# Vector-engine ordering between the GLU output and the 31-tap depthwise convolution chains of the conformer layer

A Trainium2 kernel in raw Bass, reviewed for correctness before it was run.

## The reference

~~~python
import jax, jax.numpy as jnp
from jax import lax
import numpy as np
D_MODEL = 2048
BATCH = 1
SEQ = 256
DEPTH = 2
CHUNK = 64
N_MIXERS = 2
N_LAYERS_A = (DEPTH + 1) // 2
N_LAYERS_B = DEPTH // 2
CONV_A_WIDTH = 31
CONV_B_WIDTH = 3
D_FF = 4 * D_MODEL
PLE_DIM = 256
EPS = 1e-6
kernel_name = "hybrid_conformer_shortconv_trunk"
def rmsnorm(x, g):
    xf = x.astype(jnp.float32)
    r = lax.rsqrt(jnp.mean(xf * xf, axis=-1, keepdims=True) + EPS)
    return (xf * r).astype(x.dtype) * g
def causal_depthwise_conv(x, w):
    k_width, channels = w.shape
    return lax.conv_general_dilated(
        x, w[:, None, :],
        window_strides=(1,),
        padding=[(k_width - 1, 0)],
        dimension_numbers=("NWC", "WIO", "NWC"),
        feature_group_count=channels)
def conformer_conv_module(u, w_pw1, b_pw1, w_dw, b_dw, g_norm, w_pw2, b_pw2):
    a = jnp.einsum("bsd,de->bse", u, w_pw1) + b_pw1
    val, gate = jnp.split(a, 2, axis=-1)
    v = val * jax.nn.sigmoid(gate)
    v = causal_depthwise_conv(v, w_dw) + b_dw
    v = rmsnorm(v, g_norm)
    v = jax.nn.silu(v)
    return jnp.einsum("bsd,de->bse", v, w_pw2) + b_pw2
def short_gated_conv(u, w_in, w_conv, w_out):
    bcv = jnp.einsum("bsd,de->bse", u, w_in)
    gate_b, gate_c, v = jnp.split(bcv, 3, axis=-1)
    y = gate_b * causal_depthwise_conv(gate_c * v, w_conv)
    return jnp.einsum("bsd,de->bse", y, w_out)
def squared_relu_mlp(u, w1, w2):
    hdn = jnp.square(jax.nn.relu(jnp.einsum("bsd,df->bsf", u, w1)))
    return jnp.einsum("bsf,fd->bsd", hdn, w2)
def per_layer_embedding(h, p_i, g_norm, w_proj, w_gate):
    e = jnp.einsum("bsk,kd->bsd", p_i, w_proj)
    g = jax.nn.sigmoid(jnp.einsum("bsd,de->bse", rmsnorm(h, g_norm), w_gate))
    return g * e
def setup_inputs(seed: int = 0) -> dict:
    key = jax.random.key(seed)
    ks = jax.random.split(key, 24)
    def nrm(k, shape, scale):
        return jax.random.normal(k, shape, jnp.float32) * scale
    def gain(k, shape):
        return 1.0 + 0.05 * jax.random.normal(k, shape, jnp.float32)
    D = D_MODEL
    return {
        "x": nrm(ks[0], (BATCH, SEQ, D), 1.0),
        "p": nrm(ks[1], (DEPTH, BATCH, SEQ, PLE_DIM), 1.0),
        "norm_mix": gain(ks[2], (DEPTH, D)),
        "norm_mlp": gain(ks[3], (DEPTH, D)),
        "norm_ple": gain(ks[4], (DEPTH, D)),
        "cf_w_pw1": nrm(ks[5], (N_LAYERS_A, D, 2 * D), D ** -0.5),
        "cf_b_pw1": nrm(ks[6], (N_LAYERS_A, 2 * D), 0.02),
        "cf_w_dw": nrm(ks[7], (N_LAYERS_A, CONV_A_WIDTH, D), CONV_A_WIDTH ** -0.5),
        "cf_b_dw": nrm(ks[8], (N_LAYERS_A, D), 0.02),
        "cf_norm": gain(ks[9], (N_LAYERS_A, D)),
        "cf_w_pw2": nrm(ks[10], (N_LAYERS_A, D, D), D ** -0.5),
        "cf_b_pw2": nrm(ks[11], (N_LAYERS_A, D), 0.02),
        "sc_w_in": nrm(ks[12], (N_LAYERS_B, D, 3 * D), D ** -0.5),
        "sc_w_conv": nrm(ks[13], (N_LAYERS_B, CONV_B_WIDTH, D), CONV_B_WIDTH ** -0.5),
        "sc_w_out": nrm(ks[14], (N_LAYERS_B, D, D), D ** -0.5),
        "mlp_w1": nrm(ks[15], (DEPTH, D, D_FF), D ** -0.5),
        "mlp_w2": nrm(ks[16], (DEPTH, D_FF, D), D_FF ** -0.5),
        "ple_w_proj": nrm(ks[17], (DEPTH, PLE_DIM, D), PLE_DIM ** -0.5),
        "ple_w_gate": nrm(ks[18], (DEPTH, D, D), D ** -0.5),
        "norm_final": gain(ks[19], (D,)),
    }
def reference(x, p, norm_mix, norm_mlp, norm_ple,
              cf_w_pw1, cf_b_pw1, cf_w_dw, cf_b_dw, cf_norm, cf_w_pw2, cf_b_pw2,
              sc_w_in, sc_w_conv, sc_w_out,
              mlp_w1, mlp_w2, ple_w_proj, ple_w_gate, norm_final):
    h = x
    for i in range(DEPTH):
        j = i // N_MIXERS
        u = rmsnorm(h, norm_mix[i])
        if i % N_MIXERS == 0:
            m = conformer_conv_module(u, cf_w_pw1[j], cf_b_pw1[j], cf_w_dw[j], cf_b_dw[j],
                                      cf_norm[j], cf_w_pw2[j], cf_b_pw2[j])
        else:
            m = short_gated_conv(u, sc_w_in[j], sc_w_conv[j], sc_w_out[j])
        h = h + m
        h = h + squared_relu_mlp(rmsnorm(h, norm_mlp[i]), mlp_w1[i], mlp_w2[i])
        h = h + per_layer_embedding(h, p[i], norm_ple[i], ple_w_proj[i], ple_w_gate[i])
    return rmsnorm(h, norm_final)
_drawn_inputs = setup_inputs
def setup_inputs(seed=0):
    import zlib
    import numpy as np
    out = dict(_drawn_inputs(seed))
    spreads = {}
    factors = {'norm_ple': 6.696, 'cf_b_pw1': 3.682}
    for name, (base, spread) in spreads.items():
        noise = np.random.default_rng([zlib.crc32(name.encode()), seed]).standard_normal(out[name].shape)
        drawn = base * np.exp(spread * noise) if base else spread * noise
        out[name] = __import__('jax').numpy.asarray(drawn.astype(out[name].dtype))
    for name, factor in factors.items():
        out[name] = (out[name] * factor).astype(out[name].dtype)
    return out
~~~

## The kernel before

This version failed with a data race:

~~~text
RaceCondition: Single-core race (core 0)
READ(vpad) without proper synchronization with prior op WRITE(vpad) which is DVE instruction #31, but this READ is only synchronized with DVE instructions through #30.
Prior Instruction I-8991 : DVE TensorScalarPtr wait:S[val_done]>=1 out=[dt.float32@vpad_set+30:[[1144, 128], [1, 256]]] in=[dt.float32@acc_set+1536:[[3072, 128], [1, 256]], dt.float32@vec_rows_set+688:[[720, 128], [16, 1]], dt.float32@work_set:[[2048, 128], [1, 256]]] op0=AluOpType.add reverse0=False op1=AluOpType.mult reverse1=False apply_transpose=False is_tensor_scalar_addr=False is_scalar_tensor_tensor=True is_tensor_tensor_scan=False negate_second_output=False  update:S[glu_done]++1
Current Instruction I-8992 : DVE TensorScalarPtr out=[dt.float32@tp_set:[[1024, 128], [1, 256]]] in=[dt.float32@vpad_set+6:[[1144, 128], [1, 256]], dt.float32@vec_rows_set+96:[[720, 128], [16, 1]]] op0=AluOpType.mult reverse0=False op1=AluOpType.bypass reverse1=False apply_transpose=False is_tensor_scalar_addr=False is_scalar_tensor_tensor=False is_tensor_tensor_scan=False negate_second_output=False  update:S[dve_step]++1
~~~

Parts that the change does not touch are left out, as marked.

~~~python
from contextlib import ExitStack
import concourse.bass as bass
from concourse import mybir
F32 = mybir.dt.float32
F32R = mybir.dt.float32r
ALU = mybir.AluOpType
ACT = mybir.ActivationFunctionType
AX = mybir.AxisListType
P = 128
EPS = 1e-6
NB = 512
KC = 16
HALVES = 8
TILES = 4
BLOCKS = 4
SLOTS = 4
FIELDS = ("b", "a", "T", "x", "o", "t", "xh", "s", "hd")
class Place:
    def __init__(self, n):
        self.b, self.a, self.T, self.x, self.o, self.t, self.xh, self.s, self.hd = (n[f] for f in FIELDS)
    def counts(self):
        return dict(zip(FIELDS, (self.b, self.a, self.T, self.x, self.o, self.t, self.xh, self.s, self.hd)))
# ... lines 23 to 53 left out
def trunk(nc, t_in, out):
    x, p = t_in["x"], t_in["p"]
    _, SEQ, D = x.shape
    DEPTH, _, _, PLE = p.shape
    WA = t_in["cf_w_dw"].shape[1]
    WB = t_in["sc_w_conv"].shape[1]
    assert SEQ == 2 * P and D == KC * P == BLOCKS * NB and DEPTH == 2 and PLE == 2 * P
    GROUPS = t_in["mlp_w1"].shape[2] // D
    PAD = WA - 1
    UNITS = 8
    UC = 2 * P
    CHUNKS = 2 * UNITS
    RPG = P // KC
    ROW_DW, ROW_BDW, ROW_CFN = 0, 4 * RPG, 4 * RPG + 1
    ROW_MIX, ROW_MLP, ROW_PLE, ROW_SC = 4 * RPG + 2, 4 * RPG + 4, 4 * RPG + 6, 5 * RPG
    ROW_BV = ROW_SC + WB
    ROW_BG = ROW_BV + 1
    NROWS = ROW_BG + 1
    ROW_LOADS = 10
    POOL_TAPS = 6
    SHARE = 3 * D // 8
    Q = P // TILES
    staged = nc.dram_tensor("staged", [P, 2 * NB], F32).ap()
# ... lines 77 to 84 left out
    RES = dict(T=1, x=1, o=1, t=1, xh=4, s=1)
    pw2 = place("pw2", RES)
    HID = dict(T=1, x=1, o=1, t=1, xh=1, hd=1)
# ... lines 88 to 104 left out
    NORM_CONV, NORM_MLP, NORM_PLE, NORM_WIN, NORM_FINAL = 1, (2, 5), (3, 6), 4, 7
# ... lines 106 to 108 left out
    with ctx:
        def sb(name, shape, dt=F32):
            return ctx.enter_context(nc.sbuf_tensor(name, shape, dt))
        def sem(name):
            return ctx.enter_context(nc.semaphore(name))
# ... lines 114 to 116 left out
        def early(name, shape):
            return front.enter_context(nc.sbuf_tensor(name, shape, F32))
# ... lines 119 to 123 left out
        X = [(sb("a_hi", [P, KC, 2 * P], F32R), sb("a_lo", [P, KC, 2 * P], F32R))]
# ... lines 125 to 165 left out
        acc = ctx.enter_context(nc.psum_tensor("acc", [P, 6, NB], F32))
        tp = ctx.enter_context(nc.psum_tensor("tp", [P, 4, 2 * P], F32))
# ... lines 168 to 185 left out
        relu_ready, sq_half, biased = sem("relu_ready"), sem("sq_half"), sem("biased")
        gate_done, val_done, sigm_ready, glu_done = (
            sem("gate_done"), sem("val_done"), sem("sigm_ready"), sem("glu_done"))
        conv_done, pt_done, pt_ready = sem("conv_done"), sem("pt_done"), sem("pt_ready")
        hi_ready, lo_ready, half_used = sem("hi_ready"), sem("lo_ready"), sem("half_used")
# ... lines 191 to 306 left out
        def _(pe):
# ... lines 308 to 373 left out
            for n in range(CHUNKS):
                if n >= 3:
                    pe.wait_ge(glu_done, n - 2)
                project(n // 2, n % 2, 0, gate_w, gate_done)
                if n == 0:
# ... lines 379 to 387 left out
            for e in range(HALVES):
                if e == 0:
                    pe.wait_ge(sigm_ready, CHUNKS)
                if e == 1:
                    pe.wait_ge(glu_done, CHUNKS)
                if e == 5:
                    pe.wait_ge(sq_used, CHUNKS)
# ... lines 395 to 436 left out
        def _(act):
# ... lines 438 to 571 left out
            def gate_sigmoid(n):
                act.wait_ge(gate_done, n + 1)
                if n >= 2:
                    act.wait_ge(glu_done, n - 1)
                nc.scalar.activation(sig[:, n % 2, :], acc[:, n % 3, 0:UC], ACT.Sigmoid,
                                     bias=vec[:, n, ROW_BG:ROW_BG + 1]).then_inc(sigm_ready, 1)
            def pool_products(n):
                act.wait_ge(glu_done, n + 1)
                for k in range(POOL_TAPS):
                    t = n * POOL_TAPS + k
# ... lines 582 to 678 left out
            for m in range(2):
                act.wait_ge(m_done, m + 1)
                nc.scalar.activation(zb[:, m, :], acc[:, 2 + m, :], ACT.Sigmoid,
                                     scale=rinv[:, m:m + 1]).then_inc(m_sig, 1)
                nc.scalar.activation(table_t[:, m:m + 1], ident[:, 0:1], ACT.Sqrt)
                act.wait_ge(ss_ready, last.s)
                act.wait_ge(m_res, m + 1)
                nc.scalar.activation((junk, junk2)[m], res[:, m, :], ACT.Square,
                                     accum_out=ss[:, m, BLOCKS - 1:BLOCKS]).then_inc(m_ss, 1)
                act.wait_ge(m_mean, m + 1)
                nc.scalar.activation(root[:, m:m + 1], mean[:, m:m + 1], ACT.Sqrt).then_inc(m_root, 1)
                if m == 0:
                    nc.scalar.activation(table_t[:, 2:3], ident[:, 0:1], ACT.Sigmoid)
                act.wait_ge(m_norm, m + 1)
                nc.scalar.activation(h[:, m, 0:SHARE], h[:, m, 0:SHARE], ACT.Copy,
                                     scale=fin[:, m:m + 1]).then_inc(out_act, 1)
        @block.vector
        def _(dve):
            steps = Steps(dve, dve_step)
            def split_lo(b, e):
                dve.wait_ge(hi_ready, HALVES * b + e + 1)
                nc.vector.tensor_tensor(wlo[:, e % SLOTS, :, :],
                                        raw[:, e // 2, 2 * (e % 2):2 * (e % 2) + 2, :],
                                        whi[:, e % SLOTS, :, :].bitcast(F32),
                                        ALU.subtract).then_inc(lo_ready, 1)
            def product(b, a):
                dve.wait_ge(half_used, HALVES * b + HALVES)
                if not (isinstance(a, int) and a == 0):
                    dve.wait_ge(acc_free, a)
            def pair_half(pair, m):
                return acc[:, bass.ds(2 * pair + m, 1), :]
            def scaled(dst, pair, bias_row=None):
                for m in range(2):
                    if bias_row is None:
                        last = nc.vector.tensor_scalar(dst[:, m:m + 1, :], pair_half(pair, m),
                                                       rinv[:, m:m + 1], None, ALU.mult)
                    else:
                        last = nc.vector.scalar_tensor_tensor(
                            dst[:, m:m + 1, :], pair_half(pair, m), rinv[:, m:m + 1],
                            bias[:, bias_row:bias_row + 1, :], ALU.mult, ALU.add)
                last.then_inc(acc_free, 1)
            def process(r):
                if r.kind in ("hidden", "gate", "gate_last"):
                    return
                product(r.b, r.a)
                both = acc[:, bass.ds(2 * r.pair, 2), :]
                here = h[:, :, cols(r.j)]
                if r.kind == "add":
                    dve.wait_ge(ss_ready, r.s)
                    nc.vector.tensor_tensor(here, both, here, ALU.add).then_inc(acc_free, 1)
                    return
                if r.kind == "pw2":
                    dve.wait_ge(biased, r.j + 1)
                dve.wait_ge(tr_ready, r.T)
                dve.wait_ge(ss_ready, r.s)
                nc.vector.tensor_tensor(res[:, :, :], both, here, ALU.add).then_inc(acc_free, 1)
                dve.wait_ge(acc_free, r.a + 1)
                nc.vector.sem_inc(res_ready, 1)
            def add_bias(r):
                dve.wait_ge(bias2_ready, 16)
                nc.vector.tensor_tensor(h[:, :, cols(r.j)], h[:, :, cols(r.j)],
                                        bias2[:, cols(r.j)].unsqueeze(1).to_broadcast([P, 2, NB]),
                                        ALU.add).then_inc(biased, 1)
            def add_gated(r):
                dve.wait_ge(acc_free, r.a + 1)
                steps.mark(nc.vector.tensor_tensor(zb, zb, emb[:, 0 if r.kind == "gate" else 1, :, cols(r.j)],
                                                   ALU.mult))
                steps.wait()
                dve.wait_ge(tr_ready, r.T)
                dve.wait_ge(ss_ready, r.s)
                nc.vector.tensor_tensor(res[:, :, :], zb, h[:, :, cols(r.j)], ALU.add).then_inc(res_ready, 1)
                if r.kind == "gate_last":
                    dve.wait_ge(res_ready, r.t + 1)
                    nc.vector.tensor_tensor(h[:, :, cols(r.j)], res[:, :, :],
                                            gains[:, cols(r.j)].unsqueeze(1).to_broadcast([P, 2, NB]), ALU.mult)
            turned_blocks = turned.rearrange("p (j k) t -> p j k t", j=TILES)
            res_blocks = res[:, :, :].rearrange("p m (c f j) -> p j (m c) f", j=TILES, c=4)
            def turn(T, t):
                dve.wait_ge(res_ready, t + 1)
                dve.wait_ge(staged_ready, 64 * T)
                nc.vector.transpose(out=turned_blocks, in_=res_blocks).then_inc(tr_ready, 1)
            def turn_hidden(r):
                dve.wait_ge(staged_ready, 64 * r.T)
                dve.wait_ge(sq_half, r.hd + 1)
                nc.vector.transpose(out=turned_blocks[:, :, 0:4, :], in_=res_blocks[:, :, 0:4, :])
                dve.wait_ge(res_ready, r.t + 1)
                nc.vector.transpose(out=turned_blocks[:, :, 4:8, :], in_=res_blocks[:, :, 4:8, :]).then_inc(tr_ready, 1)
            def operand_lo(xh, j, dst, gain=None):
                if gain is None:
                    dve.wait_ge(xhi_ready, xh + 1)
                    last = nc.vector.tensor_tensor(by_halves(dst[1])[:, bass.ds(4 * j, 4), :, :], xt_cols,
                                                   by_halves(dst[0])[:, bass.ds(4 * j, 4), :, :].bitcast(F32),
                                                   ALU.subtract)
                else:
                    for c in range(4):
                        dve.wait_ge(xhi_ready, xh + c + 1)
                        last = nc.vector.scalar_tensor_tensor(
                            by_halves(dst[1])[:, bass.ds(4 * j + c, 1), :, :], xt_cols[:, c:c + 1, :, :],
                            vec[:, bass.ds(4 * j + c, 1), gain],
                            by_halves(dst[0])[:, bass.ds(4 * j + c, 1), :, :].bitcast(F32), ALU.mult, ALU.subtract)
                last.then_inc(operand_ready, 1)
            def inverse_root(n, total, m, y, t):
                nc.vector.tensor_scalar(m, total, 1.0 / D, EPS, ALU.mult, ALU.add).then_inc(mean_ready, 1)
                dve.wait_ge(root_ready, n + 1)
                steps.mark(nc.vector.reciprocal(y, t))
                steps.wait()
                steps.mark(nc.vector.tensor_tensor(t, y, y, ALU.mult))
                steps.wait()
                steps.mark(nc.vector.scalar_tensor_tensor(t, t, -0.5, m, ALU.mult, ALU.mult))
                steps.wait()
                steps.mark(nc.vector.scalar_tensor_tensor(y, t, 1.5, y, ALU.add, ALU.mult))
                steps.wait()
            def norm(n, groups):
                dve.wait_ge(ss_ready, groups)
                steps.mark(nc.vector.tensor_reduce(rinv[:, :], ss[:, :, :], AX.X, ALU.add))
                steps.wait()
                inverse_root(n, rinv[:, :], mean[:, :], rinv[:, :], root[:, :])
            def run(b, before=None, after=None, between=None):
                for e in range(HALVES):
                    if e == 3 and before:
                        before()
                    split_lo(b, e)
                    if between:
                        between(e)
                if after:
                    after()
            def run_behind(b, r, dst, gain=None, new_norm=None):
                def after():
                    if r.transposed:
                        operand_lo(r.xh, r.j, dst, gain)
                def before():
                    process(r)
                    if r.kind == "gate":
                        add_gated(r)
                    if r.kind == "hidden":
                        turn_hidden(r)
                    elif r.transposed:
                        turn(r.T, r.t)
                def between(e):
                    if e == 1 and r.kind == "pw2":
                        add_bias(r)
                    if e == 3 and r.kind == "gate_last":
                        add_gated(r)
                    if e == 6 and new_norm is not None:
                        norm(*new_norm)
                run(b, before, after, between)
            def run_unit(u, dst, gain, prev, prev_dst, prev_gain, new_norm=None):
                run_behind(u.b, Result(prev, BLOCKS - 1), prev_dst, prev_gain,
                           None if new_norm is None else (new_norm, u.s))
                with dve.Fori(1, BLOCKS) as j:
                    steps.loop(j, 1, 1 if u.kind in ("gate", "gate_last") else 0)
                    run_behind(u.b + j, Result(u, j - 1), dst, gain)
                steps.end(BLOCKS)
            def run_mlp(layer, u, prev):
                up, down = mlp[layer]
                hid, gain = X[1 - u], ROW_PLE + layer
                by = distance(up[0], up[1])
                run_unit(up[0], hid, None, prev, X[u], ROW_MLP + layer, NORM_MLP[layer])
                with dve.Fori(0, GROUPS - 1) as g:
                    w2, w1 = down[0].shifted(by, g), up[1].shifted(by, g)
                    run_unit(w2, None, None, up[0].shifted(by, g), hid, None)
                    run_unit(w1, hid, None, w2, None, None)
                run_unit(down[-1], X[u], gain, up[-1], hid, None)
            def x_square(j):
                dve.wait_ge(x_ready[j], 16)
                nc.vector.scalar_tensor_tensor(work[:, j, :], h[:, 1, j * NB:(j + 1) * NB], 1.0,
                                               h[:, 1, j * NB:(j + 1) * NB], ALU.mult, ALU.mult,
                                               accum_out=ss[:, 1, j:j + 1]).then_inc(ss_dve, 1)
            def x_copy(j):
                dve.wait_ge(tp_done, j + 1)
                nc.vector.tensor_copy(xT[:, 4 * j:4 * j + 4, :], x_banks(j)[:, :, :]).then_inc(x_copied_v, 1)
            nc.vector.sem_inc(tr_ready, 1)
            x_square(1)
            x_copy(1)
            x_square(2)
            x_square(3)
            dve.wait_ge(ss_dve, 3)
            dve.wait_ge(ss_act, 5)
            norm(0, BLOCKS)
            dve.wait_ge(const_ready, 3)
            for m in range(2):
                last = nc.vector.tensor_scalar(diag[:, m, :], ident[:, :], rinv[:, m:m + 1], None, ALU.mult)
            last.then_inc(diag_ready, 1)
            x_copy(3)
            dve.wait_ge(spread_done, 1)
            steps.mark(nc.vector.tensor_copy(rb, rinv_banks))
            steps.wait()
            dve.wait_ge(vec_ready, 2)
            dve.wait_ge(x_copied_a, 2)
            dve.wait_ge(x_copied_v, 2)
            for k in range(KC):
                nc.vector.scalar_tensor_tensor(xT[:, k, :], xT[:, k, :], vec[:, k, ROW_MIX:ROW_MIX + 1], rb,
                                               ALU.mult, ALU.mult).then_inc(xs_ready, 1)
            def glu(n):
                dve.wait_ge(sigm_ready, n + 1)
                dve.wait_ge(val_done, n + 1)
                nc.vector.scalar_tensor_tensor(vpad[:, n % 4, PAD:], acc[:, 3 + n % 3, 0:UC],
                                               vec[:, n, ROW_BV:ROW_BV + 1], sig[:, n % 2, :],
                                               ALU.add, ALU.mult).then_inc(glu_done, 1)
            def taps(n):
                for k in range(POOL_TAPS, WA):
                    at, first, last = (k - POOL_TAPS) % 2, k < POOL_TAPS + 2, k >= WA - 2
                    o, src, w = conv_sum[:, n % 2, at, :], vpad[:, n % 4, k:k + 2 * P], vec[:, n, ROW_DW + k:ROW_DW + k + 1]
                    if not first:
                        steps.wait(steps.n - 1)
                    if first:
                        ins = nc.vector.tensor_scalar(o, src, w, None, ALU.mult)
                    elif last:
                        if n >= 2:
                            dve.wait_ge(conv_done, n - 1)
                        end = odd[:, n % 2, :] if at else conv[:, n, :]
                        ins = nc.vector.scalar_tensor_tensor(end, src, w, o, ALU.mult, ALU.add)
                    else:
                        ins = nc.vector.scalar_tensor_tensor(o, src, w, o, ALU.mult, ALU.add)
                    if last:
                        ins.then_inc(taps_done, 1)
                    else:
                        steps.mark(ins)
            dve.wait_ge(pt_ready, 1)
            for n in range(CHUNKS):
                glu(n)
                if n == CHUNKS - 3:
                    nc.vector.sem_inc(lo_ready, HALVES)
                if n == CHUNKS - 1:
                    nc.vector.sem_inc(half_used, HALVES)
                taps(n)
            part, root_b = rb_parts
            split_lo(pw2.b, 0)
            dve.wait_ge(sum_done, 1)
            nc.vector.tensor_scalar(part, ssb, 1.0 / D, EPS, ALU.mult, ALU.add).then_inc(mean_ready, 1)
            dve.wait_ge(root_ready, NORM_CONV + 1)
            steps.mark(nc.vector.reciprocal(rb, root_b))
            steps.wait()
            steps.mark(nc.vector.tensor_tensor(root_b, rb, rb, ALU.mult))
            steps.wait()
            steps.mark(nc.vector.scalar_tensor_tensor(root_b, root_b, -0.5, part, ALU.mult, ALU.mult))
            steps.wait()
            steps.mark(nc.vector.scalar_tensor_tensor(rb, root_b, 1.5, rb, ALU.add, ALU.mult))
            steps.wait()
            def normalise(i):
                dve.wait_ge(conv_done, 2 * i + 2)
                for n in (2 * i, 2 * i + 1):
                    last = nc.vector.scalar_tensor_tensor(conv[:, n, :], conv[:, n, :],
                                                          vec[:, n, ROW_CFN:ROW_CFN + 1], rb,
                                                          ALU.mult, ALU.mult)
                last.then_inc(n_ready, 1)
            def swish(i):
                dve.wait_ge(silu_ready, i + 1)
                g = conv[:, 2 * i:2 * i + 2, :].rearrange("p c n -> p (c n)")
                nc.vector.tensor_tensor(g, g, work[:, i % 4, :], ALU.mult).then_inc(y_full, 1)
            def swish_lo(i):
                dve.wait_ge(xhi_ready, i + 1)
                dve.wait_ge(y_full, i + 1)
                nc.vector.tensor_tensor(X[1][1][:, 2 * i:2 * i + 2, :], conv[:, 2 * i:2 * i + 2, :],
                                        X[1][0][:, 2 * i:2 * i + 2, :].bitcast(F32),
                                        ALU.subtract).then_inc(y_ready, 1)
            normalise(0)
            for i in range(UNITS):
                if i + 1 < UNITS:
                    normalise(i + 1)
                swish(i)
                if i:
                    swish_lo(i - 1)
                if i < UNITS - 1:
                    split_lo(pw2.b, i + 1)
            swish_lo(UNITS - 1)
            with dve.Fori(1, BLOCKS) as j:
                run_behind(pw2.b + j, Result(pw2, j - 1), X[0], ROW_MLP)
            run_mlp(0, 0, pw2)
            run_unit(gate[0], X[1], ROW_MIX + 1, mlp[0][1][-1], X[0], ROW_PLE, NORM_PLE[0])
            def gate_c(a):
                product(a[0], a[1])
                scaled(val, 0)
            def c_times_v(j):
                product(win.b + 3 * j + 1, win.a + 3 * j + 1)
                dve.wait_ge(tr_ready, win.T + 2 * j)
                for m in range(2):
                    last = nc.vector.scalar_tensor_tensor(res[:, m:m + 1, :], pair_half(1, m), rinv[:, m:m + 1],
                                                          val[:, m:m + 1, :], ALU.mult, ALU.mult)
                last.then_inc(acc_free, 1)
                dve.wait_ge(acc_free, win.a + 3 * j + 2)
                nc.vector.sem_inc(res_ready, 1)
                turn(win.T + 2 * j, win.t + 2 * j)
            def gate_b(j):
                product(win.b + 3 * j + 2, win.a + 3 * j + 2)
                dve.wait_ge(tr_ready, win.T + 2 * j + 1)
                scaled(res, 2)
                dve.wait_ge(acc_free, win.a + 3 * j + 3)
                nc.vector.sem_inc(res_ready, 1)
                turn(win.T + 2 * j + 1, win.t + 2 * j + 1)
            def short_taps(j):
                dve.wait_ge(vpad_ready, 32 * j + 32)
                for k in range(WB):
                    if k:
                        steps.wait()
                    for c in range(4):
                        w = vec[:, bass.ds(4 * j + c, 1), ROW_SC + k]
                        src = vpad[:, c:c + 1, PAD - WB + 1 + k:PAD - WB + 1 + k + 2 * P]
                        o = y3[:, c:c + 1, :]
                        if k == 0:
                            ins = nc.vector.tensor_scalar(o, src, w, None, ALU.mult)
                        else:
                            ins = nc.vector.scalar_tensor_tensor(o, src, w, o, ALU.mult, ALU.add)
                        if k == WB - 1 and c == 3:
                            ins.then_inc(conv_dve, 1)
                        else:
                            steps.mark(ins)
            def short_out(j):
                dve.wait_ge(xt_ready, 16 * (win.x + j) + 16)
                dve.wait_ge(conv_dve, j + 1)
                y3_cols = y3.rearrange("p c (m n) -> p c m n", m=2)
                steps.mark(nc.vector.tensor_tensor(y3_cols, xt_cols, y3_cols, ALU.mult))
                steps.wait()
                nc.vector.sem_inc(y3_ready, 1)
                dve.wait_ge(xhi_ready, win.xh + j + 1)
                nc.vector.tensor_tensor(X[0][1][:, bass.ds(4 * j, 4), :], y3,
                                        X[0][0][:, bass.ds(4 * j, 4), :].bitcast(F32),
                                        ALU.subtract).then_inc(y_ready, 1)
            run_behind(win.b, Result(gate[0], BLOCKS - 1), X[1], ROW_MIX + 1, (NORM_WIN, win.s))
            run(win.b + 1, lambda: gate_c((win.b, win.a)))
            run(win.b + 2, lambda: c_times_v(0), lambda: short_taps(0))
            with dve.Fori(1, BLOCKS) as j:
                steps.loop(j, 1, 4 * WB)
                run(win.b + 3 * j, lambda: gate_b(j - 1), lambda: short_out(j - 1))
                run(win.b + 3 * j + 1, lambda: gate_c((win.b + 3 * j, win.a + 3 * j)))
                run(win.b + 3 * j + 2, lambda: c_times_v(j), lambda: short_taps(j))
            steps.end(BLOCKS)
            run(wout.b, lambda: gate_b(BLOCKS - 1), lambda: short_out(BLOCKS - 1))
            with dve.Fori(1, BLOCKS) as j:
                run_behind(wout.b + j, Result(wout, j - 1), X[1], ROW_MLP + 1)
            run_mlp(1, 1, wout)
            g1 = gate[1]
            dve.wait_ge(final_ready, 16)
            run_behind(g1.b, Result(mlp[1][1][-1], BLOCKS - 1), X[1], ROW_PLE + 1, (NORM_PLE[1], g1.s))
            with dve.Fori(1, BLOCKS - 1) as j:
                steps.loop(j, 1, 1)
                run_behind(g1.b + j, Result(g1, j - 1), None)
            steps.end(BLOCKS - 1)
            def late_split_lo(b, e):
                dve.wait_ge(hi_ready, HALVES * b + e)
                nc.vector.tensor_tensor(late_lo[:, e - SLOTS, :, :],
                                        raw[:, e // 2, 2 * (e % 2):2 * (e % 2) + 2, :],
                                        late_hi[:, e - SLOTS, :, :].bitcast(F32),
                                        ALU.subtract).then_inc(lo_ready, 1)
            r = Result(g1, BLOCKS - 2)
            for e in range(SLOTS - 1):
                split_lo(r.b + 1, e)
            for e in range(SLOTS, HALVES):
                late_split_lo(r.b + 1, e)
            dve.wait_ge(hi_ready, HALVES * r.b + 2 * HALVES)
            split_lo(r.b + 1, SLOTS - 1)
            add_gated(r)
            tail = cols(BLOCKS - 1)
            dve.wait_ge(ss_ready, g1.s + BLOCKS - 1)
            for m in range(2):
                total, y, t = mean[:, m:m + 1], fin[:, m:m + 1], fin_t[:, m:m + 1]
                dve.wait_ge(m_sig, m + 1)
                steps.mark(nc.vector.tensor_tensor(zb[:, m, :], zb[:, m, :], emb[:, 1, m, tail], ALU.mult))
                steps.wait()
                nc.vector.tensor_tensor(res[:, m, :], zb[:, m, :], h[:, m, tail], ALU.add).then_inc(m_res, 1)
                dve.wait_ge(m_res, m + 1)
                steps.mark(nc.vector.tensor_tensor(h[:, m, tail], res[:, m, :], gains[:, tail], ALU.mult))
                dve.wait_ge(m_ss, m + 1)
                steps.mark(nc.vector.tensor_reduce(total, ss[:, m, :], AX.X, ALU.add))
                steps.wait()
                nc.vector.tensor_scalar(total, total, 1.0 / D, EPS, ALU.mult, ALU.add).then_inc(m_mean, 1)
                dve.wait_ge(m_root, m + 1)
                steps.mark(nc.vector.reciprocal(y, root[:, m:m + 1]))
                steps.wait()
                steps.mark(nc.vector.tensor_tensor(t, y, y, ALU.mult))
                steps.wait()
                steps.mark(nc.vector.tensor_tensor(t, t, total, ALU.mult))
                steps.wait()
                steps.mark(nc.vector.tensor_scalar(t, t, -0.5, 1.5, ALU.mult, ALU.add))
                steps.wait()
                nc.vector.tensor_tensor(y, y, t, ALU.mult).then_inc(m_norm, 1)
                dve.wait_ge(m_norm, m + 1)
                nc.vector.tensor_scalar(h[:, m, SHARE:], h[:, m, SHARE:], y, None, ALU.mult).then_inc(out_dve, 1)
        @block.gpsimd
        def _(pool):
            nc.gpsimd.memset(ident[:, :], 0.0).then_inc(const_ready, 1)
            nc.gpsimd.memset(vpad[:, :, 0:PAD], 0.0).then_inc(const_ready, 1)
            pool.wait_ge(const_ready, 2)
            nc.gpsimd.affine_select(out=ident[:, :], in_=ident[:, :], compare_op=ALU.not_equal, fill=1.0,
                                    base=0, pattern=[[-1, P]], channel_multiplier=1).then_inc(const_ready, 1)
            nc.gpsimd.memset(ones, 1.0).then_inc(ones_ready, 1)
            pool_steps = Steps(pool, pool_step)
            def add_products(n):
                o = part_sum[:, n % 2, :]
                for i in range(1, POOL_TAPS):
                    t = n * POOL_TAPS + i
                    pool.wait_ge(made_ready, t + 1)
                    if i == 1:
                        nc.gpsimd.tensor_tensor(o, made[:, (t - 1) % 4, :], made[:, t % 4, :], ALU.add
                                                ).then_inc(made_used, 2)
                    else:
                        pool.wait_ge(made_used, t)
                        nc.gpsimd.tensor_tensor(o, made[:, t % 4, :], o, ALU.add).then_inc(made_used, 1)
            def join_taps(n):
                o = part_sum[:, n % 2, :]
                pool.wait_ge(made_used, POOL_TAPS * n + POOL_TAPS)
# ... lines 1080 to 1102 left out
_INS = ["x", "p", "norm_mix", "norm_mlp", "norm_ple", "cf_w_pw1", "cf_b_pw1", "cf_w_dw", "cf_b_dw",
        "cf_norm", "cf_w_pw2", "cf_b_pw2", "sc_w_in", "sc_w_conv", "sc_w_out", "mlp_w1", "mlp_w2",
        "ple_w_proj", "ple_w_gate", "norm_final"]
def kernel(**inputs):
# ... lines 1107 to 1112 left out
    for name in _INS:
        a = _np.ascontiguousarray(inputs[name])
        arrays[f"in_{name}"] = a
        args[name] = nc.dram_tensor(f"in_{name}", a.shape, _mybir.dt.from_np(a.dtype), kind="ExternalInput").ap()
    shape = arrays["in_x"].shape
    out = nc.dram_tensor("out_0", shape, _mybir.dt.float32, kind="ExternalOutput").ap()
# ... lines 1119 to 1122 left out
~~~

## The change

The Vector engine builds each gated chunk in a padded ring buffer and then applies taps 6 to 30 of the depthwise convolution to it, while the first six taps are handled by the Scalar and Pool engines. The taps run as two alternating accumulation chains, so that each instruction waits only for the one two places earlier. The change makes the taps of chunk `n` wait on `glu_done` for that chunk before they read `vpad`. This orders the read after the write on the same engine, which the earlier run reported as unsynchronised.

~~~diff
--- before.py
+++ after.py
@@ -875,8 +875,9 @@
                 nc.vector.scalar_tensor_tensor(vpad[:, n % 4, PAD:], acc[:, 3 + n % 3, 0:UC],
                                                vec[:, n, ROW_BV:ROW_BV + 1], sig[:, n % 2, :],
                                                ALU.add, ALU.mult).then_inc(glu_done, 1)
             def taps(n):
+                dve.wait_ge(glu_done, n + 1)
                 for k in range(POOL_TAPS, WA):
                     at, first, last = (k - POOL_TAPS) % 2, k < POOL_TAPS + 2, k >= WA - 2
                     o, src, w = conv_sum[:, n % 2, at, :], vpad[:, n % 4, k:k + 2 * P], vec[:, n, ROW_DW + k:ROW_DW + k + 1]
                     if not first:
~~~

## The check

The check is the build for the chip, then a run in the instruction-level simulator with its race detector on. The run must end, and the outputs must be finite and agree with the reference within bounds. The ways it can end:

A. it passes
B. a data race: two accesses to the same memory (SBUF, PSUM or DRAM) that nothing orders, a PSUM bank conflict among them
C. a semaphore race: a wait that different increments can meet, or an increment or clear that is not ordered with a wait and can change what the wait sees
D. deadlock or hang: instructions wait on each other for ever, whether the build finds the cycle, the simulator stops, or the run times out
E. NaN or inf turns up in an output or on the way
F. wrong values: finite, but they differ from the reference by more than the check allows
G. a read of memory that was never written or still holds another tile's data, or an access out of bounds
H. the build refuses the kernel: no space, an operand or instruction that the hardware rules do not allow, or a check of the builder such as low-precision accumulation
I. the chip stops the program with an error

## The review, before the run

**The reported race.** `glu(n)` writes `vpad[:, n % 4, PAD:]` and increments `glu_done`. `taps(n)` now begins with `dve.wait_ge(glu_done, n + 1)`. In the code shown only `glu` increments this semaphore, once per chunk, so the value `n + 1` can only come from `glu(n)`. The producer is issued earlier on the same queue, so the wait cannot deadlock. This race is closed.

**The two tap chains.** The Trainium skill's VectorE page says that program order and the drain do not make a same-engine read-after-write safe. The earlier error shows that the detector demands a wait too. Each tap must therefore be checked.
- `k` runs from 6 to 30, and `at = (k - 6) % 2` selects the accumulator in `conv_sum`. Tap `k` reads what tap `k - 2` wrote.
- Let B be `steps.n` on entry. Taps 6 to 28 are marked, so the mark of tap `k` is B + k − 5.
- For `k` from 8 to 29, `steps.n` is B + k − 6. `steps.wait(steps.n - 1)` then asks for B + k − 7, which is exactly the mark of tap `k - 2`. At `k = 29` that is B + 22, tap 27. These are correct.
- Tap 29 has `last` true, so it does `ins.then_inc(taps_done, 1)` and does not call `steps.mark`. `steps.n` stays at B + 23.
- At `k = 30`, `steps.wait(steps.n - 1)` again asks for B + 22, tap 27. Tap 30 has `at = 0` and reads `conv_sum[:, n % 2, 0, :]`, last written by tap 28, whose mark is B + 23.

No other wait covers tap 28. `dve.wait_ge(conv_done, n - 1)` applies only for `n >= 2` and concerns chunk `n - 2`. Nothing waits on `taps_done` here. At `n = 0` the read by tap 30 is ordered only through tap 27, while the write is by tap 28. On silicon the intervening tap 29 may hide this, but the waits do not order it. The class body of `Steps` is not shown. Its use elsewhere (`mark` counts, `wait()` waits for the whole count) fits this reading, and the alternating chains make sense only under it.

**Checked and found safe.**
- Reuse of `conv_sum` at chunk `n + 2`: the step waits in chunk `n + 1` come after all Vector work of chunk `n`.
- `odd[:, n % 2, :]`: the wait for `conv_done >= n - 1` covers the join of chunk `n - 2`.
- `sig[:, n % 2, :]`: ACT waits `glu_done >= n - 1`, so `glu(n - 2)` has read it.
- `acc` banks `n % 3` and `3 + n % 3`: PE waits `glu_done >= n - 2`, so chunk `n - 3` has been consumed.
- PSUM space: `acc` takes six banks and `tp` two, eight in all. The tap instructions have one PSUM tensor input and fp32 output, which is legal.
- `vpad` indices: the tap slice ends at 30 + 256 = 286, the row length implied by the reported stride 1144 = 4 × 286. The pad columns are memset by Pool under `const_ready`.
- Values: 25 taps on DVE and 6 products on ACT/Pool make 31.

**Less certain.** ACT also reads the four-slot `vpad` ring in `pool_products`. Its order against `gate_sigmoid`, and the Pool join, are in lines not shown. The later phases depend on code that no shown run has reached.

**Least trusted place.** The last tap, where `steps.wait(steps.n - 1)` follows an unmarked instruction.

Chances: A 9, B 83, C 2, D 2, E 1, F 1, G 1, H 1, I 0.

Forecast: B.

## The result

The version failed with a data race.

~~~text
RaceCondition: Single-core race (core 0)
READ(tp) without proper synchronization with prior op WRITE(tp) which is DVE instruction #54, but this READ is only synchronized with DVE instructions through #53.
Prior Instruction I-9036 : DVE TensorScalarPtr wait:S[dve_step]>=27 out=[dt.float32@tp_set:[[1024, 128], [1, 256]]] in=[dt.float32@vpad_set+28:[[1144, 128], [1, 256]], dt.float32@vec_rows_set+448:[[720, 128], [16, 1]], dt.float32@tp_set:[[1024, 128], [1, 256]]] op0=AluOpType.mult reverse0=False op1=AluOpType.add reverse1=False apply_transpose=False is_tensor_scalar_addr=False is_scalar_tensor_tensor=True is_tensor_tensor_scan=False negate_second_output=False  update:S[dve_step]++1
Current Instruction I-9040 : DVE TensorScalarPtr wait:S[dve_step]>=28 out=[dt.float32@conv_set:[[4096, 128], [1, 256]]] in=[dt.float32@vpad_set+30:[[1144, 128], [1, 256]], dt.float32@vec_rows_set+480:[[720, 128], [16, 1]], dt.float32@tp_set:[[1024, 128], [1, 256]]] op0=AluOpType.mult reverse0=False op1=AluOpType.add reverse1=False apply_transpose=False is_tensor_scalar_addr=False is_scalar_tensor_tensor=True is_tensor_tensor_scan=False negate_second_output=False  update:S[taps_done]++1
~~~

## The repair

A later version passed the same check. Against the failing version:

~~~diff
--- before.py
+++ after.py
@@ -875,19 +875,19 @@
                 nc.vector.scalar_tensor_tensor(vpad[:, n % 4, PAD:], acc[:, 3 + n % 3, 0:UC],
                                                vec[:, n, ROW_BV:ROW_BV + 1], sig[:, n % 2, :],
                                                ALU.add, ALU.mult).then_inc(glu_done, 1)
             def taps(n):
                 dve.wait_ge(glu_done, n + 1)
                 for k in range(POOL_TAPS, WA):
                     at, first, last = (k - POOL_TAPS) % 2, k < POOL_TAPS + 2, k >= WA - 2
                     o, src, w = conv_sum[:, n % 2, at, :], vpad[:, n % 4, k:k + 2 * P], vec[:, n, ROW_DW + k:ROW_DW + k + 1]
                     if not first:
-                        steps.wait(steps.n - 1)
+                        steps.wait(steps.n - 1 if k < WA - 1 else steps.n)
                     if first:
                         ins = nc.vector.tensor_scalar(o, src, w, None, ALU.mult)
                     elif last:
                         if n >= 2:
                             dve.wait_ge(conv_done, n - 1)
                         end = odd[:, n % 2, :] if at else conv[:, n, :]
                         ins = nc.vector.scalar_tensor_tensor(end, src, w, o, ALU.mult, ALU.add)
                     else:
                         ins = nc.vector.scalar_tensor_tensor(o, src, w, o, ALU.mult, ALU.add)
~~~

## Why

**The fault.** In `taps(n)` each tap from the third on should wait for the tap two places earlier, because the two chains alternate through `at = (k - POOL_TAPS) % 2`. The line `steps.wait(steps.n - 1)` gives that only while the instruction just before it has been counted by `steps.mark`. The last two taps are not counted. They take the branch `ins.then_inc(taps_done, 1)` and leave `steps.n` unchanged.

**The arithmetic for `n = 0`.** Before the first tap, `dve_step` has six marks: five from `norm(0, BLOCKS)` (the reduce, the reciprocal and three more in `inverse_root`) and one from `steps.mark(nc.vector.tensor_copy(rb, rinv_banks))`. Taps 6 to 28 then carry marks 7 to 29, so tap 27 is mark 28 and tap 28 is mark 29.
- Tap 28 finds `steps.n` at 28 and waits for 27, the mark of tap 26. The message shows this on the prior instruction: `wait:S[dve_step]>=27`, reading `vpad_set+28`.
- Tap 29 finds `steps.n` at 29 and waits for 28, tap 27. This is its true producer in chain 1. Its own increment goes to `taps_done`.
- Tap 30 again finds 29 and again waits for 28, tap 27. Its producer in chain 0 is tap 28, mark 29. The current instruction shows `wait:S[dve_step]>=28`, reading `vpad_set+30` and the accumulator at `tp_set`.

The instruction numbers agree. The first report gave the GLU write as #31, so tap 6 is #32, tap 28 is #54 and tap 27 is #53. The message says the read of #54's output is synchronised only through #53. Nothing else covers it: `dve.wait_ge(conv_done, n - 1)` is skipped for `n < 2`, and the Vector code shown never waits on `taps_done`.

**Relation to the change under review.** The added `dve.wait_ge(glu_done, n + 1)` removed the first report, since the race on `vpad` no longer appears. The tap wait was already in the earlier version, and the earlier stop came before this place was reached.

**The repair.** The diff touches one line: `steps.wait(steps.n - 1 if k < WA - 1 else steps.n)`. For `k = 30`, `WA - 1` is 30, so the wait becomes `steps.n`, which is 29 in chunk 0 and hence the mark of tap 28. For `k` from 8 to 29 the old value stays, and it was right there. This is a cure: the reader now waits on the completion increment of the instruction that wrote its input. No other line changed between the failing and the passing version, so this line alone accounts for the difference.

**Not settled.** The same arithmetic holds in every later chunk, with 23 more marks per chunk, but the failing run stopped at the first report, so the taps of later chunks were not reached. The body of `Steps` is left out. The two printed wait values match the count above. Whether the failing version would have computed right values is not shown.

## On a chip

No run on a chip is shown. The Trainium skill's VectorE page measured stale same-engine reads between consecutive Vector instructions and says one intervening Vector instruction removed them; here tap 29 stands between tap 28 and tap 30, so harm looks unlikely. Those measurements were not of this instruction chain accumulating in PSUM, so this gives no guarantee.

## The review in hindsight

The review named the cause and chose the right letter. The deciding step was following `steps.n` through the branch that does not mark: "Tap 29 has `last` true, so it does `ins.then_inc(taps_done, 1)` and does not call `steps.mark`. `steps.n` stays at B + 23." From that it derived that tap 30 waits for tap 27 while its input comes from tap 28. With B = 6 its B + 22 is the 28 printed in the message.

It also did not stop once the reported race was closed. It used the first report as evidence that the checker demands a wait between Vector instructions, and then checked every tap against that rule. The remark that tap 29 may hide the fault on silicon agrees with the skill page. The reading of `Steps` was an inference from its uses, stated as such, and the printed wait values bear it out. There is no real flaw in the steps that mattered.

## What to carry to other kernels

When a wait is written relative to a running counter, such as "one less than the count so far", list the mark of each instruction and check the wait of each reader, above all the last ones. An instruction that signals a different semaphore does not advance the counter, so a relative wait whose distance counts back across it points too early. A race report may name only the first fault met: after curing it, check the rest of the same loop under the same rule before taking the loop as ordered.
